# A change to a kernel

A Trainium2 kernel in raw Bass. Each change is traced through the code before it is run; then its result is given, and at the end why.

## The inputs

From the reference program:

~~~python
D_MODEL = 1024
BATCH = 1
SEQ = 256
DEPTH = 2
HEAD_DIM = 64
RET_HEADS = (3 * D_MODEL // 8) // HEAD_DIM
MOBA_HEADS = (3 * D_MODEL // 8) // HEAD_DIM
CONV_GROUPS = (D_MODEL // 4) // HEAD_DIM
RET_WIDTH = RET_HEADS * HEAD_DIM
MOBA_WIDTH = MOBA_HEADS * HEAD_DIM
CONV_WIDTH = CONV_GROUPS * HEAD_DIM
MIX_WIDTH = RET_WIDTH + MOBA_WIDTH + CONV_WIDTH
IN_WIDTH = 4 * RET_WIDTH + 3 * MOBA_WIDTH + 2 * CONV_WIDTH
D_FF = ((8 * D_MODEL // 3 + 255) // 256) * 256
RET_CHUNK = 256
RET_ROT_BASE = 10000.0
MOBA_BLOCK = 256
MOBA_TOPK = 3
MOBA_QBLOCK = 128
ROPE_THETA = 500000.0
ROPE_DIMS = HEAD_DIM // 4
CONV_KERNEL = 31
FFN_RES_WEIGHT = 0.5
EPS = 1e-6
PAD_MULT = 256
ROPE_DIM = HEAD_DIM // 4
Q_BLOCK = 128
NEG_INF = -1e30
RMS_EPS = 1e-6
NSA_HEADS = 4
NSA_CMP_LEN = 32
NSA_CMP_STRIDE = 16
NSA_CMP_HIDDEN = 128
NSA_SEL_LEN = 64
NSA_SEL_TOPK = 16
NSA_WINDOW = 512
NSA_FORCE_SCORE = 1e4
DIL_PATTERNS = ((128, 1), (512, 4), (2048, 16))
DIL_HEADS_PER_GROUP = 2
def setup_inputs(seed=0):
    out = dict(first_inputs(seed))
    for name, value in second_inputs(seed + 1).items():
        if name != "x":
            out[name + "_2"] = value
    return out
def setup_inputs(seed=0):
    import zlib
    import numpy as np
    out = dict(_drawn_inputs(seed))
    spreads = {}
    factors = {'ffn1_norm': 3.795,
     'conv_b': 2.842,
     'conv_ln_g': 5.642,
     'conv_ln_b': 6.081,
     'ffn2_norm': 5.314,
     'final_norm': 2.775,
     'norm_g_2': 3.057,
     'nsa_cmp_pe_2': 7.726}
    for name, (base, spread) in spreads.items():
        noise = np.random.default_rng([zlib.crc32(name.encode()), seed]).standard_normal(out[name].shape)
        drawn = base * np.exp(spread * noise) if base else spread * noise
        out[name] = jnp.asarray(drawn.astype(out[name].dtype))
    for name, factor in factors.items():
        out[name] = (out[name] * factor).astype(out[name].dtype)
    return out
~~~

## The kernel

This version passes the check below. Parts that the changes do not touch are left out, as marked.

~~~python
import concourse.bass as bass
from concourse import mybir
import numpy as np
from contextlib import ExitStack
F32 = mybir.dt.float32
F32R = mybir.dt.float32r
I32 = mybir.dt.int32
ALU = mybir.AluOpType
ACT = mybir.ActivationFunctionType
AX = mybir.AxisListType
P = 128
D = 1024
FF = 2816
# ... lines 14 to 20 stand in the diff
    for name, n in CONST_PARTS:
        out[name] = (at, n)
        at += n
    return out, at
def constants():
    cols, n = const_cols()
    c = np.zeros((P, n), np.float32)
    def put(name, a):
        o, w = cols[name]
        c[:, o:o + w] = np.asarray(a, np.float32).reshape(P, w)
    i = np.arange(P)[:, None]
    j = np.arange(P)[None, :]
    put("ident", np.eye(P))
    put("ones", np.ones((P, P)))
    m = np.zeros((P, 3, 2, P))
    for g, dil in enumerate((1, 4, 16)):
        off = (j >= i) if g == 0 else ((i - j) % dil == 0)
# ... lines 38 to 43 stand in the diff
    f = np.float32
    lg = np.log1p(-np.exp2(f(-5.0) - np.arange(6, dtype=np.float32))).astype(np.float32)
    dec = np.zeros((P, 6, 2 * P), np.float32)
# ... lines 47 to 86 left out
class Weights:
    def __init__(self, A):
        self.A, self.units, self.ada_at = A, [], 0
        ada = [0] * 5 + ADA_BY
        for si, kind in enumerate(SUBS):
# ... lines 92 to 97 left out
            elif kind in ("F1", "F2"):
                b = int(kind[1]) - 1
                W = A["ffn_w_in_2"][l, b]
# ... lines 101 to 112 left out
    def gemm(self, label, W, K, c0, w):
        nk = 4 if w > 256 else 8
        for k0 in range(0, K, nk):
            n = min(nk, K - k0)
            self.units.append(dict(kind="w", label=label, nk=n, w=w, per=2 if w > 256 else 4,
                                   src=[(wview(W, k0, n, c0, w), 0, w)]))
    def ada(self, upto, a, b):
        n = upto - self.ada_at
        for m in range(n):
# ... lines 122 to 124 left out
            W = self.A["ada_w_2"][l]
            self.units.insert(a + (b - a) * (2 * m + 1) // (2 * n) + m, dict(
                kind="a", label=None, nk=4, w=512, q=q, half=half,
                src=[(wview(W, 4 * half, 4, (6 * j + i) * 512, 512), 0, 512)]))
# ... lines 129 to 140 left out
    def mix1(self, l):
        A = self.A
        for n in ORDER1:
            self.gemm(n, A["w_in"][l], 8, *L1CH[n])
        W = A["w_out"][l]
# ... lines 146 to 149 left out
    def mix2(self, l, ada):
        A = self.A
        W = A["mix_w_in_2"][l]
# ... lines 153 to 161 left out
        for k0 in (0, 4):
            for h in range(2):
                self.units.append(dict(kind="w", label="wo2", nk=4, w=512, per=2,
                                       src=[(wview(A["mix_w_out_2"][l], k0, 4, 512 * h, 512), 0, 512)]))
        self.ada(ada, len(self.units) - 20, len(self.units) - 8)
class Memory:
    def __init__(self, nc, ctx):
        self.nc, self.top, self.end = nc, (nc.sbuf_base + 63) // 64 * 64, 0
        cols, NC = const_cols()
        self.cst = self.sb("cst", [P, NC])
        def C(name):
# ... lines 173 to 179 stand in the diff
        self.sin2 = C("sin2").rearrange("p (t f) -> p t f", t=2)
        self.cmpm = C("cmpm").rearrange("p (t n) -> p t n", t=2)
        self.cmp01 = C("cmp01").rearrange("p (t n) -> p t n", t=2)
        sb, at = self.sb, self.at
# ... lines 184 to 222 left out
        self.pt = [sb(f"pt{i}", [P, 768]) for i in range(2)]
        self.ptT = [sb(f"ptT{i}", [P, 768]) for i in range(2)]
        self.ym = sb("ym", [P, 2, D])
        self.small = sb("small", [P, 256])
# ... lines 227 to 231 left out
        self.qk = {n: sb("T" + n, [P, 3, S]) for n in ("rq", "rk")}
# ... lines 233 to 237 left out
        self.mv = sb("mv", [P, 2, 384])
# ... lines 239 to 245 left out
        self.qn = sb("qn", [P, 2, S])
        self.kd = sb("kd", [P, 4, S])
        self.vn = sb("vn", [P, 2, 2, 64])
        self.vd = sb("vd", [P, 2, 384])
        self.vf = sb("vf", [P, 2, 384])
        self.ng = sb("ng", [P, 2, 12])
# ... lines 252 to 263 left out
        ps = [ctx.enter_context(nc.psum_tensor(f"ps{i}", [P, 512], F32))[:, :] for i in range(4)]
        self.s45 = ctx.enter_context(nc.psum_tensor("s45", [P, 1024], F32))
        ps += [self.s45[:, 0:512], self.s45[:, 512:1024]]
        ps += [ctx.enter_context(nc.psum_tensor(f"ps{i}", [P, 512], F32))[:, :] for i in range(6, 8)]
        self.ps = ps
    def at(self, name, shape, dt, at):
        return self.nc.alloc_sbuf_tensor_at(name, shape, dt, offset=at)
    def sb(self, name, shape, dt=F32):
# ... lines 272 to 280 left out
        self.handle, self.engine, self.n, self.at = handle, engine, 0, {}
# ... lines 282 to 288 left out
        self.lo, self.vec = (Sem(sem(n), "DVE") for n in ("s_lo", "s_vec"))
        self.pow = Sem(sem("s_pow"), "POOL")
        self.raw = [Landed(sem(f"s_raw{i}")) for i in range(NR)]
        self.bias = [Landed(sem(f"s_bias{i}")) for i in range(2)]
        self.x = [Landed(sem(f"s_x{i}")) for i in range(2)]
        self.cst0, self.cst, self.rows1, self.rows2, self.misc, self.foxb, self.gain, self.out = (
            Landed(sem(n)) for n in ("s_cst0", "s_cst", "s_rows1", "s_rows2", "s_misc", "s_foxb", "s_gain", "s_out"))
# ... lines 296 to 301 left out
class Order:
# ... lines 303 to 308 left out
        self.free = [None] * 8
# ... lines 310 to 315 left out
        self.pt_free, self.ptT_free, self.zt_free = [None, None], [None, None], [None, None]
# ... lines 317 to 321 left out
    def new(self, sem, name):
        self.ids[name] = self.ids.get(name, 0) + 1
        return sem, (name, self.ids[name])
    def wait_ge(self, *events):
        for ev in events:
            if ev is None or self.count:
                continue
            sem, key = ev
            if sem.engine is None:
                value, at, who = key, key, sem
            else:
                (value, at), who = sem.at[key], sem.engine
            if self.seen.get(who, 0) < at:
                self.e.wait_ge(sem.handle, value)
                self.seen[who] = at
    def then_inc(self, ins, event):
        sem, key = event
        ins.then_inc(sem.handle, 1)
        self.place += 1
        if self.count:
            assert key not in sem.at, key
            sem.n += 1
            sem.at[key] = (sem.n, self.place)
# ... lines 345 to 402 left out
        done = (self.s.act if i >= 4 else self.s.vec, ("ada", q))
        self.sum_mod(q, b)
        self.keep_mod(q, s, i, b, done)
        self.free[b] = (self.s.vec, ("modsum", q)) if i in (2, 3) else done
# ... lines 407 to 438 left out
        done = self.new(self.s.act, "sq")
# ... lines 440 to 444 left out
        done = self.new(self.s.pow, "rr")
# ... lines 446 to 462 left out
        for n, (k, b, tk) in enumerate(p):
# ... lines 464 to 477 left out
        for n, (k, b, tk) in enumerate(p):
# ... lines 479 to 501 left out
        self.free[b] = (self.s.vec, ("scaled", s, 7))
# ... lines 503 to 542 left out
        done = self.new(self.s.vec, "x")
# ... lines 544 to 546 left out
        self.free[b] = self.xr[t, h] = done
    def add_part(self, t, h, b, tok, ga, done):
        pass
    def into_x(self, label, banks2, X, K, ready, ga, nx, hook, start=None, td=None):
        turned, p = nx is None, None
        for h in range(2):
# ... lines 553 to 561 left out
            if h == 0:
                b0 = b
# ... lines 564 to 636 left out
    def gate(self, t, b, w, tg, rs, done):
        pass
# ... lines 639 to 663 left out
    def scores(self, st):
        n = self.nstep
        self.nstep += 1
        st.i = n % 2
        if st.wide:
            st.base, st.bb = 0, (4, 5)
        else:
            st.base, st.bb = 512 * (n % 2), (4 + n % 2,)
        st.w = [w for name in st.need for w in st.rdy[name]] + st.w
# ... lines 673 to 685 stand in the diff
        st.blocks = []
        for sgm in st.segs:
            o = sgm["o"]
            for pi, (q, k, w) in enumerate(sgm["parts"]):
                for kb in range(w // P):
                    st.blocks.append((sgm, o, pi, kb))
                    o += P
        st.turned = {}
# ... lines 694 to 699 left out
                st.turned[i] = tc
        self.pt_free[st.i] = tk
    def turn_part(self, st, r0, n, tk, tc):
# ... lines 703 to 721 stand in the diff
    def job(self, label, done):
        self.jobs.append(dict(label=label, k=0, b=None, done=done))
# ... lines 724 to 738 left out
    def turn_y(self, k, after, pos, dst):
        b = self.next_t()
        tk, th, tl = self.new(self.s.turned, "y"), self.new(self.s.act, "y"), self.new(self.s.vec, "y")
        self.y_part(k, after, pos, dst, b, tk, th, tl)
        self.free[b] = tl
        self.y_turned = tk
# ... lines 745 to 761 stand in the diff
        self.rotate_part(z, cos, sin, n, half, after, done)
        self.rt_free = done
# ... lines 764 to 766 left out
    def heads_in(self, b, tk, zi, rot, rs):
        z = self.m.zt[zi]
        for t in range(2):
            r = self.new(self.s.act, "zin")
            self.rows_part(z[:, t, 0:384], b[t], 384, tk, rs, t, ACT.Copy, self.zt_free[zi], r)
            self.free[b[t]] = r
        if rot is not None:
# ... lines 774 to 782 stand in the diff
        for t in range(2):
            r = self.new(self.s.act, "rows")
            self.rows_part(dst[:, t, 0:w], b[t], w, tk, rs, t, f, None, r)
# ... lines 786 to 789 left out
    def mix1(self, l, nx):
        m, s = self.m, self.s
        rdy = {}
# ... lines 793 to 816 left out
        def q_done(n, zi, rot):
            def done(b, tk):
                r = self.heads_in(b, tk, zi, rot, True)
                def post():
                    rdy[n] = self.heads_out(m.qk[n], zi, r)
                self.posts.append((self.taken, post))
            return done
        def v_done(n, dst, f=ACT.Copy):
# ... lines 825 to 830 left out
        done = {"c": c_done, "mv": v_done("mv", m.mv), "rv": v_done("rv", m.rv), "rg": v_done("rg", m.rg, ACT.Silu)}
        zi = 0
        for n in ORDER1:
            if n not in done:
                done[n] = q_done(n, zi, rope if n[0] == "m" else ret)
                zi = 1 - zi
# ... lines 837 to 844 left out
        steps = []
        for h in range(6):
            lo = 64 * (h % 2)
# ... lines 848 to 854 stand in the diff
        tok = conv["tok"]
        normed = (s.act, ("normed", l))
# ... lines 857 to 881 left out
        heads, read = {}, []
        for h in range(8):
            if h < 6:
                n = self.nstep
                self.nstep += 1
                b, at = 4 + n % 2, h % 4
# ... lines 888 to 891 left out
            if h > 1:
                hh = h - 2
                at, d, t2 = heads[hh]
# ... lines 895 to 919 left out
        self.pt_free = [tk, tk]
# ... lines 921 to 942 left out
    def mix2(self, l, a, nx):
        m, s = self.m, self.s
        rdy, kdr = {}, {}
        cst = (s.cst, 16)
# ... lines 947 to 957 left out
        def n1_done(b, tk):
# ... lines 959 to 967 left out
            def post():
                rdy["qn"], tkq = self.turn_heads(lambda i, t: z[:, t, i * P:(i + 1) * P], 2, m.qn, [rdy["ro"]])
                self.zt_free[0] = tkq
                for j in range(4):
                    b = self.next_t()
                    tk, kdr[j] = self.new(s.turned, "kd"), self.new(s.act, "kd")
                    self.turn_kd(l, j, b, tk, kdr[j])
                    self.free[b] = kdr[j]
# ... lines 976 to 986 stand in the diff
            rdy["dv"] = self.rows_out(m.vd, b, tk, 384, False)
        def fv_done(b, tk):
# ... lines 989 to 1012 left out
        self.job("n0", n0_done)
        self.job("n1", n1_done)
        self.job("dq", q_done("dq", 0, rope2))
        self.job("dk", q_done("dk", 1, rope2))
# ... lines 1017 to 1023 stand in the diff
            self.job("mg", mg_done(i))
        while "qn" not in rdy:
            self.fill()
        self.cmp_blocks(l, kdr)
# ... lines 1028 to 1036 left out
        self.free[b] = (s.act, ("hidT", l))
# ... lines 1038 to 1040 left out
        self.free[b] = (s.vec, ("vbd", l, 3))
# ... lines 1042 to 1049 left out
        self.pt_free[0] = (s.turned, ("cmpp", l))
        self.free[6] = (s.act, ("cmppT", l))
        self.fill()
# ... lines 1053 to 1059 stand in the diff
                lo = 64 * (h % 2)
# ... lines 1061 to 1071 stand in the diff
            for t in range(2):
                st = Step()
                st.wide = t == 1
                w = P * (t + 1)
                parts = []
                for g in range(3):
# ... lines 1078 to 1087 stand in the diff
        ndil = len(steps)
        forgot = {}
        for h in range(6):
            lo = 64 * (h % 2)
            buf = m.zt[h % 2][:, :, :].rearrange("p t n -> p (t n)")
            lb, fm = buf[:, 0:256].rearrange("p (t q) -> p t q", t=2), buf[:, 256:640]
# ... lines 1094 to 1100 stand in the diff
                b = self.next_t()
                st.foxw = forgot[h] = (s.vec, ("fm", l, h, 1))
                self.fox_matrix(l, h, b, lb, fm)
                self.free[b] = forgot[h]
            st.pre, st.need, st.rdy = (pre0, pre1), ("fq", "fk", "fv"), rdy
# ... lines 1106 to 1200 left out
        self.free[5] = (self.s.vec, "cols1")
# ... lines 1202 to 1230 left out
class Tensor(Order):
# ... lines 1232 to 1292 left out
    def spread_rr(self, s, b):
        m = self.m
        self.wait_ge((self.s.vec, ("dg", s)), self.free[b])
        self.then_inc(self.e.matmul(m.ps[b][:, 0:S], m.ones, m.dg[:, :], start=True, stop=True),
# ... lines 1297 to 1305 left out
    def score_part(self, st):
        m = self.m
        self.wait_ge(*[self.free[b] for b in st.bb], *st.w)
        for sgm in st.segs:
# ... lines 1310 to 1313 left out
        self.then_inc(ins, st.scored)
    def turn_part(self, st, r0, n, tk, tc):
        m = self.m
        for i in range(n):
            sgm, o, _, _ = st.blocks[r0 + i]
            self.wait_ge(sgm["exp"], self.free[6])
            ins = self.transpose(m.ps[6][:, i * P:(i + 1) * P], m.pt[st.i][:, o:o + P])
        self.then_inc(ins, tk)
    def value_part(self, st):
        m = self.m
        for sgm in st.segs:
            idx = [i for i, bl in enumerate(st.blocks) if bl[0] is sgm]
            o = st.i * 128 + sgm["t"] * 64
            for n, i in enumerate(idx):
                _, _, pi, kb = st.blocks[i]
# ... lines 1329 to 1331 left out
        self.then_inc(ins, st.valued)
    def y_part(self, k, after, pos, dst, b, tk, th, tl):
        m = self.m
        self.wait_ge(*after, self.free[b])
        for i in range(2):
            for t in range(2):
# ... lines 1338 to 1344 stand in the diff
            for t in range(2):
                ins = self.transpose(m.ps[b][:, i * 256 + t * P:i * 256 + (t + 1) * P], z(b0 + i, t))
        self.then_inc(ins, tk)
# ... lines 1348 to 1367 left out
        ins = e.matmul(m.ps[b][:, 256:384], k[:, P:S], q[:, P:S], start=True, stop=True)
# ... lines 1369 to 1376 left out
    def turn_kd(self, l, j, b, tk, done):
        m = self.m
        self.wait_ge((self.s.vec, ("vn", l)), self.free[b])
# ... lines 1380 to 1386 left out
        ins = e.matmul(m.ps[b][:, 8:14], m.tri[:, 0:P], m.logf[:, 1, :], start=False, stop=True)
# ... lines 1388 to 1408 left out
        ins = e.matmul(m.ps[b][:, 64:128], m.ptT[0][:, 256:384], m.w2d[:, l, 2, :], start=True, stop=True)
        self.then_inc(ins, (s.prod, ("kv", l)))
    def cmp_scores(self, l, qn):
        m = self.m
        for h in (0, 2, 1, 3):
            lo, b = 64 * (h % 2), 4 + h % 2
            self.wait_ge((self.s.vec, ("kc", l)), *qn, self.free[b])
# ... lines 1416 to 1420 left out
    def cmp_turn_p(self, l):
# ... lines 1422 to 1424 left out
        self.then_inc(self.transpose(m.ps[6][:, P:S], m.pt[0][:, P:S]), (self.s.turned, ("cmpp", l)))
# ... lines 1426 to 1436 left out
        ins = e.matmul(m.ps[b][:, 128:256], lb[:, 1, :], m.tri[:, 0:P], start=False, stop=True)
        self.then_inc(ins, (self.s.prod, ("fmx", l, h)))
    def branch(self, j, hs, nk, kpos, br, banks):
        m, s, e, X = self.m, self.s, self.e, self.k.X
# ... lines 1441 to 1451 left out
class Scalar(Order):
    engine = "ACT"
    def begin(self):
        k, m, s, e = self.k, self.m, self.s, self.e
        e.dma_start(m.cst[:, 0:258], k.A["cst"][:, 0:258]).then_inc(s.cst0.handle, 16)
        for i, n in enumerate(("ffn1_norm", "mix_norm", "ffn2_norm")):
            e.dma_start(m.rows1[16 * i:16 * i + 16, :], k.A[n].rearrange("l (k p) -> (l k) p", p=P)).then_inc(s.rows1.handle, 16)
    def setup_parts(self, b):
# ... lines 1460 to 1464 left out
        self.wait_ge((s.vec, "angabs"), (s.cst, 16))
        self.then_inc(e.activation(m.cos1[:, :, :], m.an[2][:, :, :], ACT.Sin, scale=-1.0, bias=m.phalf[:, 1:2]),
# ... lines 1467 to 1471 left out
        ins = self.e.activation(m.wh[j % NH][:, 0:n], m.raw[u % NR][:, k0 * w:k0 * w + n], ACT.Copy)
        self.then_inc(ins, (s.hi, j))
    def split_acc(self, q):
        m, s = self.m, self.s
        self.wait_ge((s.vec, ("mac", q, 7)), (s.prod, ("red", q - 1)) if q else None)
        self.then_inc(self.e.activation(m.ach[:, :], m.acc[q % 2][:, :], ACT.Copy), (s.act, ("ach", q)))
    def keep_mod(self, q, s, i, b, done):
# ... lines 1479 to 1483 left out
        self.then_inc(self.e.activation(m.gaB[s % 2][:, o:o + 512], m.ps[b], ACT.Copy,
                                        scale=1.0 if s % 3 == 1 else 0.5), done)
# ... lines 1486 to 1496 left out
    def v_hi(self, k, b, tk, s, done):
        m = self.m
        self.wait_ge(tk, self.ada[s][3])
        for kk in range(2):
            ins = self.e.activation(m.vT[:, k + kk, :], m.ps[b][:, kk * 256:(kk + 1) * 256], ACT.Copy,
                                    scale=m.Gc[s % 2][:, k + kk:k + kk + 1])
# ... lines 1503 to 1506 left out
        ins = self.e.activation(m.xh[:, k, :], m.vT[:, k, :], ACT.Identity, bias=m.shc[s % 2][:, k:k + 1])
        self.then_inc(ins, (self.s.act, ("shh", s, k)))
    def gate(self, t, b, w, tg, rs, done):
        m = self.m
        self.wait_ge(tg, self.sg_free[t], self.rr_at if rs else None)
        if rs:
            ins = self.e.activation(m.sg[t][:, 0:w], m.ps[b][:, 0:w], ACT.Silu, scale=m.rr[:, t:t + 1])
        else:
            ins = self.e.activation(m.sg[t][:, 0:w], m.ps[b][:, 0:w], ACT.Silu)
        self.then_inc(ins, done)
    def h_part(self, c, i, b, tk, th, tl):
# ... lines 1518 to 1520 left out
        self.then_inc(self.e.activation(m.hTh[:, k:k + 2, :].rearrange("p k s -> p (k s)"), m.ps[b], ACT.Copy), th)
    def score_part(self, st):
# ... lines 1523 to 1530 stand in the diff
        self.wait_ge(tk, self.ptT_free[st.i])
        ins = self.e.activation(m.ptT[st.i][:, r0 * P:(r0 + n) * P], m.ps[6][:, 0:n * P], ACT.Copy)
        self.then_inc(ins, tc)
    def y_part(self, k, after, pos, dst, b, tk, th, tl):
# ... lines 1535 to 1543 stand in the diff
        self.wait_ge(tk, self.rr_at if rs else None, after)
        if rs:
            ins = self.e.activation(dst, m.ps[b][:, 0:w], f, scale=m.rr[:, t:t + 1])
        else:
            ins = self.e.activation(dst, m.ps[b][:, 0:w], f)
        self.then_inc(ins, done)
    def glu(self, b, tk, u):
        m = self.m
        for t in range(2):
            self.wait_ge(tk, self.rr_at, self.zt_free[0])
            self.then_inc(self.e.activation(m.zt[0][:, t, 0:256], m.ps[b[t]][:, 256:512], ACT.Sigmoid,
                                            scale=m.rr[:, t:t + 1]), (self.s.act, ("sigmoid", u[t][1])))
# ... lines 1556 to 1558 left out
        ins = self.e.activation(m.upad[:, :, 30:286], m.ps[b].rearrange("p (c s) -> p c s", c=2), ACT.Copy)
# ... lines 1560 to 1565 left out
    def conv_norm(self, l, i):
        m = self.m
        if i == 7:
            self.wait_ge((self.s.vec, ("cn", l, 6)))
            self.then_inc(self.e.activation(m.ym[:, :, 768:1024], m.yc[:, :, :], ACT.Silu), (self.s.act, ("normed", l)))
# ... lines 1571 to 1575 left out
    def nsa_rows(self, l, after):
        m = self.m
        self.wait_ge((self.s.vec, ("gatesin", l)))
        self.then_inc(self.e.activation(m.ng[:, :, :], m.ng[:, :, :], ACT.Sigmoid), (self.s.act, ("gates", l)))
# ... lines 1580 to 1588 left out
    def fox_rows(self, l, b, t, tk, done):
# ... lines 1590 to 1592 left out
        self.then_inc(self.e.activation(m.logf[:, t, :], m.ps[b][:, 384:390], ACT.Copy), done)
    def fox_forget(self, l, after):
# ... lines 1595 to 1597 left out
        self.then_inc(e.activation(ab, ab, ACT.Exp, scale=-1.0), (s.act, ("fexp", l)))
        self.wait_ge((s.act, ("fexp", l)))
        self.then_inc(e.activation(ab, ab, ACT.Ln, bias=1.0), (s.act, ("flog", l)))
    def cmp_hidden(self, l, kv, b):
        m = self.m
        self.wait_ge((self.s.prod, ("cmp1", l, kv)), self.pt_free[kv])
        self.then_inc(self.e.activation(m.pt[kv][0:15, 512:640], m.ps[b][0:15, 0:P], ACT.Silu), (self.s.act, ("hid", l, kv)))
# ... lines 1605 to 1610 left out
    def cmp_scores(self, l, qn):
        p15 = self.k.p15
        self.wait_ge((self.s.vec, ("cmpc", l)))
        self.then_inc(self.e.activation(p15, p15, ACT.Exp, scale=0.125), (self.s.act, ("cmpe", l)))
    def cmp_turn_p(self, l):
        m = self.m
        self.wait_ge((self.s.turned, ("cmpp", l)))
        self.then_inc(self.e.activation(m.ptT[0][:, 384:640], m.ps[6][:, 0:256], ACT.Copy), (self.s.act, ("cmppT", l)))
# ... lines 1619 to 1625 left out
        g = self.m.gts[:, t, br, 512 * hf:512 * hf + 512]
        self.wait_ge(after)
        self.then_inc(self.e.activation(g, g, ACT.Sigmoid), (self.s.act, ("gated", l, br, hf, t)))
class Vector(Order):
    engine = "DVE"
    def own(self, ins, name):
        ev = self.new(self.s.vec, name)
        self.then_inc(ins, ev)
        return ev
    def begin(self):
        m, s = self.m, self.s
        self.wait_ge((s.turned, "rows1"))
        self.then_inc(self.e.tensor_copy(m.cols1[:, :], m.ps[5][:, 0:104]), (s.vec, "cols1"))
    def setup_parts(self, b):
# ... lines 1640 to 1649 left out
        self.wait_ge((s.vec, "posf"), (s.cst, 16))
        for i in range(2):
            ins = e.tensor_scalar(m.an[0][:, i, :], m.inv, m.posf[:, i:i + 1], None, ALU.mult)
        self.wait_ge(self.own(ins, "turns"))
        magic = 12582912.0
        ins = e.tensor_scalar(a1, a0, float(np.float32(1 / (2 * np.pi))), magic, ALU.mult, ALU.add)
        self.wait_ge(self.own(ins, "turns"))
        ins = e.tensor_scalar(a1, a1, -magic, None, ALU.add)
        self.wait_ge(self.own(ins, "turns"))
# ... lines 1659 to 1661 left out
        for c in (c1, c2, c3):
            ins = e.scalar_tensor_tensor(out=a0, in0=a1, scalar=-c, in1=a0, op0=ALU.mult, op1=ALU.add)
            self.wait_ge(self.own(ins, "turns"))
        pi = float(np.nextafter(np.float32(np.pi), np.float32(0)))
        self.then_inc(e.tensor_scalar(a0, a0, pi, -pi, ALU.min, ALU.max), (s.vec, "angle"))
# ... lines 1667 to 1677 left out
        ins = self.e.tensor_tensor(m.wl[j % NH][:, 0:n], m.raw[u % NR][:, k0 * w:k0 * w + n], hi, ALU.subtract)
# ... lines 1679 to 1684 left out
        ins = self.e.scalar_tensor_tensor(out=a, in0=m.raw[u % NR][:, k * 512:k * 512 + 512], scalar=m.condT[:, kk:kk + 1],
                                          in1=a if kk else m.bt[q % 2][:, :], op0=ALU.mult, op1=ALU.add)
        self.then_inc(ins, (s.vec, ("mac", q, kk)))
    def split_acc(self, q):
        m, s = self.m, self.s
        self.wait_ge((s.act, ("ach", q)))
        self.then_inc(self.e.tensor_tensor(m.acl[:, :], m.acc[q % 2][:, :], m.ach[:, :].bitcast(F32), ALU.subtract),
                      (s.vec, ("acl", q)))
    def keep_mod(self, q, s, i, b, done):
# ... lines 1694 to 1699 left out
        ins = e.tensor_tensor(v, v, m.ident.unsqueeze(1).broadcast_to([P, 4, P]), ALU.mult)
        self.wait_ge(self.own(ins, "picked"))
        if i < 2:
            self.wait_ge(self.col_free[s % 2])
            self.then_inc(e.tensor_reduce(m.shc[s % 2][:, o:o + 4], v, AX.X, ALU.add), done)
            return
        self.then_inc(e.tensor_reduce(m.ms[:, 4:8], v, AX.X, ALU.add), (self.s.vec, ("modsum", q)))
# ... lines 1707 to 1710 left out
    def scale_part(self, summed, done):
        m, e = self.m, self.e
        self.wait_ge(*[self.sq[t, h] for t in range(2) for h in range(2)])
        ins = e.tensor_tensor(m.ms[:, 0:2], m.ssq[:, 0:2], m.ssq[:, 2:4], ALU.add)
        self.wait_ge(self.own(ins, "squares"))
        self.then_inc(e.tensor_scalar(m.ms[:, 2:4], m.ms[:, 0:2], 1.0 / D, EPS, ALU.mult, ALU.add), summed)
# ... lines 1717 to 1727 left out
        ins = self.e.tensor_tensor(m.vT[:, k:k + 2, :], m.ps[b].rearrange("p (k s) -> p k s", k=2),
                                   m.Gc[s % 2][:, k:k + 2].unsqueeze(2).broadcast_to([P, 2, S]), ALU.mult)
# ... lines 1730 to 1744 left out
        ins = self.e.scalar_tensor_tensor(out=m.xl[:, k, :], in0=m.vT[:, k, :], scalar=m.shc[s % 2][:, k:k + 1],
                                          in1=m.xh[:, k, :].bitcast(F32), op0=ALU.add, op1=ALU.subtract)
        self.then_inc(ins, (self.s.vec, ("shl", s, k)))
    def add_part(self, t, h, b, tok, ga, done):
# ... lines 1749 to 1755 left out
        else:
            self.wait_ge(self.ada[ga[0]][4 + h])
            ins = e.tensor_tensor(m.ps[b], m.ps[b], m.gaB[ga[0] % 2][:, h * 512:(h + 1) * 512], ALU.mult)
            self.wait_ge(self.own(ins, "gained"))
# ... lines 1760 to 1772 left out
    def h_part(self, c, i, b, tk, th, tl):
        m = self.m
        k = 4 * c + i
        hi, lo = (a[:, k:k + 2, :].rearrange("p k s -> p (k s)") for a in (m.hTh, m.hTl))
# ... lines 1777 to 1822 stand in the diff
        self.then_inc(self.e.tensor_tensor(lo, self.m.ps[b], hi.bitcast(F32), ALU.subtract), tl)
    def rotate_part(self, z, cos, sin, n, half, after, done):
        m, e = self.m, self.e
        c = cos.unsqueeze(2).broadcast_to([P, 2, n, half])
        s = sin.unsqueeze(2).broadcast_to([P, 2, n, half])
# ... lines 1828 to 1833 left out
        self.wait_ge(self.own(e.tensor_tensor(r[3], x1, s, ALU.mult), "turned"))
        e.tensor_tensor(x1, r[0], r[1], ALU.subtract)
        self.then_inc(e.tensor_tensor(x2, r[2], r[3], ALU.add), done)
# ... lines 1837 to 1845 left out
    def tap(self, l, k, c, after, done):
        m, e = self.m, self.e
        w = m.cols2[:, (2 * l + c) * 31 + k:(2 * l + c) * 31 + k + 1]
        a, src = m.cacc[:, c, :], m.upad[:, c, k:k + 256]
# ... lines 1850 to 1855 left out
    def conv_norm(self, l, i):
# ... lines 1857 to 1871 left out
        if i == 1:
            self.wait_ge(self.own(e.tensor_scalar(s0, s0, 1.0 / 64, None, ALU.mult), "mean"))
# ... lines 1874 to 1876 left out
        elif i == 3:
            self.wait_ge(self.own(e.tensor_reduce(three(s1), z4, AX.X, ALU.add), "var"))
# ... lines 1879 to 1888 left out
    def ret_scores(self, l, h, b, d, after, free, done):
        m, e = self.m, self.e
        self.wait_ge((self.s.prod, ("rets", l, h)), free, (self.s.cst, 16))
        e.tensor_tensor(d[:, 0:256], m.ps[b][:, 0:256], m.decay[:, h, :], ALU.mult)
        self.then_inc(e.tensor_tensor(d[:, 256:384], m.ps[b][:, 256:384], m.decay[:, h, 0:P], ALU.mult), done)
    def ret_norm(self, l, j, read, gate):
# ... lines 1895 to 1899 left out
        self.wait_ge(self.own(e.tensor_tensor(q, y, y, ALU.mult), "squared"))
        ins = e.tensor_reduce(sm0.rearrange("p (t h) -> p t h", t=2), q.rearrange("p t (h e) -> p t h e", e=64), AX.X, ALU.add)
        self.wait_ge(self.own(ins, "summed"))
        self.then_inc(e.tensor_scalar(sm1, sm0, 1.0 / 64, EPS, ALU.mult, ALU.add), (s.vec, ("retms", l, j)))
        self.wait_ge(gate)
        ins = e.tensor_tensor(g, g, y, ALU.mult)
        self.wait_ge(self.own(ins, "gated"), (s.pow, ("retrr", l, j)))
        ins = e.tensor_tensor(q.rearrange("p t (h e) -> p t h e", e=64), g.rearrange("p t (h e) -> p t h e", e=64),
                              sm2.rearrange("p (t h) -> p t h", t=2).unsqueeze(3).broadcast_to([P, 2, 2, 64]), ALU.mult)
        self.then_inc(ins, (s.vec, ("yret", l, j)))
    def nsa_rows(self, l, after):
# ... lines 1911 to 1913 left out
        for j, src in enumerate((z[:, :, 256:320], z[:, :, 320:384], z[:, :, 384:448], z1[:, :, 0:64])):
# ... lines 1915 to 1917 left out
        self.then_inc(e.tensor_copy(m.vn[:, :, 1, :], z1[:, :, 64:128]), (s.vec, ("vn", l)))
        self.then_inc(e.tensor_copy(m.ng[:, :, :], z1[:, :, 128:140]), (s.vec, ("gatesin", l)))
# ... lines 1920 to 1928 left out
        ins = e.tensor_scalar(lf, lf, 0.0, None, ALU.min)
        self.wait_ge(self.own(ins, "least"), (s.act, ("flog", l)))
        self.then_inc(e.tensor_tensor(lf, lf, ab, ALU.subtract), (s.vec, ("lf", l)))
    def fox_sums(self, l, b):
        m, s = self.m, self.s
        self.wait_ge((s.prod, ("fsum", l)))
        src = m.ps[b][:, 0:16].rearrange("p (t n) -> p t n", t=2)[:, :, 0:6]
        self.then_inc(self.e.tensor_copy(m.cq[:, :, :], src), (s.vec, ("cq", l)))
    def cmp_blocks(self, l, kdr):
        m, s, e = self.m, self.s, self.e
        e.memset(m.small[:, 128:192], 0.0)
        for kv in range(2):
            pe = m.cols3[:, (2 * l + kv) * 16:(2 * l + kv) * 16 + 16].unsqueeze(2)
            blk = m.ptT[kv][:, 0:240].rearrange("p (j n) -> p j n", j=16)
            src = m.kd[:, kv, 0:256].rearrange("p (n j b) -> p j n b", b=2, j=8)[:, :, :, 0]
# ... lines 1944 to 2007 left out
        ins = e.scalar_tensor_tensor(out=fm[:, P:3 * P], in0=m.ps[b][:, 0:256], scalar=m.cq[:, 1, h:h + 1], in1=m.causal,
                                     op0=ALU.subtract, op1=ALU.subtract)
# ... lines 2010 to 2013 left out
        done = (s.vec, ("gprod", l, hf, bi, t))
# ... lines 2015 to 2037 left out
        ins = self.e.tensor_tensor(m.rr[:, :], m.ms[:, 2:4], m.phalf[:, 0:1].broadcast_to([P, 2]), ALU.pow)
# ... lines 2039 to 2049 left out
        ins = self.e.tensor_tensor(sm2, sm1, m.phalf[:, 0:1].broadcast_to([P, 4]), ALU.pow)
        self.then_inc(ins, (s.pow, ("retrr", l, j)))
class Sync(Order):
    engine = "SP"
    def begin(self):
        k, m, s, e = self.k, self.m, self.s, self.e
        A, cst = k.A, k.A["cst"]
# ... lines 2057 to 2078 left out
    def load(self, u, after):
# ... lines 2080 to 2085 left out
        for piece in un["src"]:
            src, c0, w = piece[:3]
            k0, k1 = piece[3:] if len(piece) > 3 else (0, un["nk"])
            self.e.dma_start(view[:, k0:k1, c0:c0 + w], src).then_inc(self.s.raw[u % NR].handle, 16)
    def bias_row(self, q, after):
# ... lines 2091 to 2096 left out
        src = self.k.A["ada_b_2"][l:l + 1, o:o + 512]
        self.e.dma_start(self.m.bt[q % 2][0:1, :], src).then_inc(self.s.bias[q % 2].handle, 16)
    def fox_forget(self, l, after):
        self.wait_ge(self.foxb_free)
        src = self.k.A["fox_f_bias_2"][l].partition_broadcast(P)
        self.e.dma_start(self.m.small[:, 208:214], src).then_inc(self.s.foxb.handle, 16)
    def load_w1(self, l, after):
        self.wait_ge(after)
        for kv in range(2):
            dst = self.m.w1b[kv][:, :].rearrange("p (j n) -> p j n", n=128)
            src = self.k.A["nsa_cmp_w1_2"][l, kv].rearrange("(j p) n -> p j n", p=P)
            self.e.dma_start(dst, src).then_inc(self.s.w1[kv].handle, 16)
    def load_gain(self, n):
        self.wait_ge(self.gab_free[0] if n else None)
        src = self.k.A["final_norm_g_2" if n else "final_norm"].partition_broadcast(P)
# ... lines 2112 to 2119 left out
class Kernel:
# ... lines 2121 to 2126 left out
        self.X, self.Y, self.Y1, self.H = (self.parts(*self.halves[n]) for n in ("x", "y", "y1", "h"))
        self.p15 = m.pt[0][:, 0:256].rearrange("p (t h n) -> p t h n", t=2, h=4)[:, :, :, 0:15]
    def parts(self, hi, lo):
# ... lines 2130 to 2156 left out
def kernel(**inputs):
# ... lines 2158 to 2163 left out
    for name, a in given.items():
        arrays[f"in_{name}"] = a
        A[name] = nc.dram_tensor(f"in_{name}", a.shape, mybir.dt.from_np(a.dtype), kind="ExternalInput").ap()
# ... lines 2167 to 2170 left out
~~~

## The check

Each version is built for the chip and then run in the instruction-level simulator with its race detector on. The run must end, and the outputs must be finite and agree with the reference within bounds. A version can fail by a data race, a semaphore race, a deadlock, NaN or inf, wrong values, a read of memory that it has not written, or a refusal by the build. The simulator fills memory that was never written with NaN and refuses most reads of bytes that still belong to an earlier tile.

## Change 1, to the kernel above

~~~diff
--- before.py
+++ after.py
@@ -14,7 +14,7 @@
 S = 256
 NEG = -1e30
 EPS = 1e-6
-CONST_PARTS = [("ident", 128), ("ones", 128), ("phalf", 2), ("masks", 3 * 256), ("causal", 256), ("decay", 6 * 256),
+CONST_PARTS = [("ident", 128), ("ones", 128), ("phalf", 2), ("masks", 3 * 256), ("masks0", 3 * 128), ("causal", 256), ("decay", 6 * 256),
                ("tri", 256), ("cos2", 16), ("sin2", 16), ("inv", 40), ("cmpm", 30), ("cmp01", 30)]
 def const_cols():
     at, out = 0, {}
@@ -38,6 +38,7 @@
         m[:, g, 0] = np.where(off, 0.0, NEG)
         m[:, g, 1] = np.where((j <= i) & ((i - j) % dil == 0), 0.0, NEG)
     put("masks", m)
+    put("masks0", m[:, :, 1])
     cm = np.zeros((P, 2, P))
     cm[:, 1] = np.where(j <= i, 0.0, NEG)
     put("causal", cm)
@@ -173,7 +174,7 @@
             o, w = cols[name]
             return self.cst[:, o:o + w]
         self.ident, self.ones, self.tri, self.phalf = C("ident"), C("ones"), C("tri"), C("phalf")
-        self.masks = C("masks").rearrange("p (g k) -> p g k", g=3)
+        self.masks, self.masks0 = C("masks"), C("masks0")
         self.causal, self.inv = C("causal"), C("inv")
         self.decay = C("decay").rearrange("p (h c) -> p h c", h=6)
         self.cos2 = C("cos2").rearrange("p (t f) -> p t f", t=2)
@@ -673,13 +674,11 @@
         st.scored = self.new(self.s.prod, "score")
         for sgm in st.segs:
             sgm["w"] = sum(w for _, _, w in sgm["parts"])
-            for name in ("sum", "neg", "rec"):
-                sgm[name] = self.new(self.s.vec, name)
-            sgm["max"] = self.new(self.s.vec, "max")
+            sgm["least"] = self.new(self.s.vec, "least")
             sgm["exp"] = self.new(self.s.act, "exp")
         self.score_part(st)
         for b in st.bb:
-            self.free[b] = st.segs[-1]["sum"]
+            self.free[b] = st.segs[-1]["least"]
     def score_part(self, st):
         pass
     def turn(self, st):
@@ -703,19 +702,18 @@
         pass
     def values(self, st):
         st.valued = self.new(self.s.prod, "value")
-        for sgm in st.segs:
-            sgm["out"] = self.new(self.s.vec, "out")
+        st.done = self.new(self.s.vec, "out")
         self.value_part(st)
         self.ptT_free[st.i] = st.valued
-        st.done = self.free[7] = st.segs[-1]["out"]
+        self.free[7] = st.done
     def value_part(self, st):
         pass
-    def pair_step(self, i, qT, kT, v, mask, outf, w, scale=0.125):
+    def pair_step(self, i, qT, kT, v, mask, col, w, scale=-0.125):
         st = Step()
         st.wide = False
         st.segs = [dict(t=0, o=0, parts=[(qT[:, 0:P], kT[:, 0:P], P)], mask=mask[:, P:2 * P] if mask is not None else None),
                    dict(t=1, o=P, parts=[(qT[:, P:S], kT[:, 0:S], S)], mask=mask)]
-        st.v, st.out, st.w, st.fox, st.foxw, st.scale, st.pre = (lambda pi, kb: v(kb)), outf, list(w), None, None, scale, None
+        st.v, st.col, st.w, st.fox, st.foxw, st.scale, st.pre = (lambda pi, kb: v(kb)), col, list(w), None, None, scale, None
         st.need, st.rdy, st.gate = (), None, None
         st.sm = self.m.small[:, 8 * (i % 8):8 * (i % 8) + 8]
         return st
@@ -745,17 +743,17 @@
         return tl
     def y_part(self, k, after, pos, dst, b, tk, th, tl):
         pass
-    def turn_heads(self, z, nb, dst, after):
+    def turn_heads(self, z, nb, dst, after, scale=1.0):
         out = []
         for b0 in range(0, nb, 2):
             b = self.next_t()
             n = min(2, nb - b0)
             tk, r = self.new(self.s.turned, "z"), self.new(self.s.act, "z")
-            self.heads_part(z, b0, n, dst, after, b, tk, r)
+            self.heads_part(z, b0, n, dst, after, scale, b, tk, r)
             self.free[b] = r
             out.append(r)
         return out, tk
-    def heads_part(self, z, b0, n, dst, after, b, tk, r):
+    def heads_part(self, z, b0, n, dst, after, scale, b, tk, r):
         pass
     def rotate(self, z, cos, sin, n, half, after):
         done = self.new(self.s.vec, "rot")
@@ -774,9 +772,9 @@
             cos, sin, half, w = rot
             r = self.rotate(z[:, :, 0:384].rearrange("p t (n f) -> p t n f", f=64), cos, sin, 6, half, [r, w])
         return r
-    def heads_out(self, dst, zi, after):
+    def heads_out(self, dst, zi, after, scale=1.0):
         z = self.m.zt[zi]
-        d, tk = self.turn_heads(lambda i, t: z[:, t, i * P:(i + 1) * P], 3, dst, [after])
+        d, tk = self.turn_heads(lambda i, t: z[:, t, i * P:(i + 1) * P], 3, dst, [after], scale)
         self.zt_free[zi] = tk
         return d
     def rows_out(self, dst, b, tk, w, rs, f=ACT.Copy):
@@ -848,7 +846,7 @@
             steps.append(self.pair_step(
                 h, m.qk["mq"][lo:lo + 64, h // 2, :], m.qk["mk"][lo:lo + 64, h // 2, :],
                 lambda kb, h=h: m.mv[:, kb, 64 * h:64 * h + 64], m.causal,
-                lambda t, h=h: m.ym[:, t, 384 + 64 * h:448 + 64 * h], rdy["mq"] + rdy["mk"] + rdy["mv"]))
+                384 + 64 * h, rdy["mq"] + rdy["mk"] + rdy["mv"]))
         self.attention(steps, step_fill)
         ymoba = steps[-1].done
         taps(31)
@@ -976,11 +974,11 @@
                 self.pt_free = [tk, tk]
             self.posts.append((self.taken, post))
         rope2 = (m.cos2, m.sin2, 8, cst)
-        def q_done(n, zi, rot):
+        def q_done(n, zi, rot, scale=1.0):
             def done(b, tk):
                 r = self.heads_in(b, tk, zi, rot, False)
                 def post():
-                    rdy[n] = self.heads_out(m.qk[n], zi, r)
+                    rdy[n] = self.heads_out(m.qk[n], zi, r, scale)
                 self.posts.append((self.taken, post))
             return done
         def dv_done(b, tk):
@@ -1017,7 +1015,7 @@
         for _ in range(6):
             self.fill()
         self.job("dv", dv_done)
-        self.job("fq", q_done("fq", 0, None))
+        self.job("fq", q_done("fq", 0, None, -0.125))
         self.job("fk", q_done("fk", 1, None))
         self.job("fv", fv_done)
         for i in range(6):
@@ -1053,7 +1051,6 @@
         self.cmp_values(l, rdy["gates"])
         self.ptT_free = [(s.prod, ("cmpv", l))] * 2
         self.free[7] = (s.vec, ("cmpy", l, 1))
-        ycur = {(t, h): (s.vec, ("cmpy", l, t)) for t in range(2) for h in range(4)}
         steps = []
         for which in range(2):
             for h in range(4):
@@ -1061,11 +1058,9 @@
                 st = self.pair_step(
                     len(steps), m.qn[lo:lo + 64, h // 2, :], m.kd[lo:lo + 64, 2 + which, :],
                     lambda kb, which=which: m.vn[:, kb, which, :], m.causal,
-                    lambda t, h=h: m.ym[:, t, 64 * h:64 * h + 64],
-                    rdy["qn"] + [kdr[2 + which], rdy["vn"]])
-                st.gate = lambda t, h=h, which=which: m.ng[:, t, 3 * h + 1 + which:3 * h + 2 + which]
-                st.before = lambda t, h=h: ycur[t, h]
-                st.after = lambda t, ev, h=h: ycur.update({(t, h): ev})
+                    64 * h, rdy["qn"] + [kdr[2 + which], rdy["vn"]])
+                st.gate = m.ng[:, :, 3 * h + 1 + which]
+                st.before = (lambda st=steps[h]: st.done) if which else (lambda: (s.vec, ("cmpy", l, 1)))
                 steps.append(st)
         nnsa = len(steps)
         for h in range(2):
@@ -1078,10 +1073,10 @@
                     hh = 2 * g + h
                     lo = 64 * (hh % 2)
                     parts.append((m.qk["dq"][lo:lo + 64, hh // 2, t * P:(t + 1) * P], m.qk["dk"][lo:lo + 64, hh // 2, 0:w], w))
-                st.segs = [dict(t=t, o=0, parts=parts, mask=m.masks[:, :, P:2 * P] if t == 0 else m.masks)]
+                st.segs = [dict(t=t, o=0, parts=parts, mask=m.masks if t else m.masks0)]
                 st.v = lambda pi, kb, h=h: m.vd[:, kb, 64 * (2 * pi + h):64 * (2 * pi + h) + 64]
-                st.out = lambda t, h=h: m.ym[:, t, 256 + 64 * h:320 + 64 * h]
-                st.w, st.fox, st.foxw, st.scale, st.pre, st.gate = [], None, None, 0.125, None, None
+                st.col = 256 + 64 * h
+                st.w, st.fox, st.foxw, st.scale, st.pre, st.gate = [], None, None, -0.125, None, None
                 st.need, st.rdy = ("dq", "dk", "dv"), rdy
                 st.sm = m.small[:, 8 * (len(steps) % 8):8 * (len(steps) % 8) + 8]
                 steps.append(st)
@@ -1094,7 +1089,7 @@
             st = self.pair_step(
                 len(steps), m.qk["fq"][lo:lo + 64, h // 2, :], m.qk["fk"][lo:lo + 64, h // 2, :],
                 lambda kb, h=h: m.vf[:, kb, 64 * h:64 * h + 64], None,
-                lambda t, h=h: m.ym[:, t, 384 + 64 * h:448 + 64 * h], [], scale=1.0)
+                384 + 64 * h, [], scale=1.0)
             def pre0(st, h=h, lb=lb):
                 self.fox_spread(l, h, lb, forgot[h - 2] if h > 1 else self.zt_free[h])
             def pre1(st, h=h, lb=lb, fm=fm):
@@ -1338,7 +1333,7 @@
                 ins = self.transpose(m.ps[b][:, i * 256 + t * P:i * 256 + (t + 1) * P],
                                      m.ym[:, t, k[i] * P:(k[i] + 1) * P])
         self.then_inc(ins, tk)
-    def heads_part(self, z, b0, n, dst, after, b, tk, r):
+    def heads_part(self, z, b0, n, dst, after, scale, b, tk, r):
         m = self.m
         self.wait_ge(*after, self.free[b])
         for i in range(n):
@@ -1523,8 +1518,8 @@
         m = self.m
         for sgm in st.segs:
             t, d = sgm["t"], m.pt[st.i][:, sgm["o"]:sgm["o"] + sgm["w"]]
-            self.wait_ge(sgm["neg"])
-            self.then_inc(self.e.activation(d, d, ACT.Exp, bias=st.sm[:, 2 + t:3 + t], scale=st.scale,
+            self.wait_ge(sgm["least"])
+            self.then_inc(self.e.activation(d, d, ACT.Exp, bias=st.sm[:, t:t + 1], scale=-1.0,
                                             accum_out=st.sm[:, 4 + t:5 + t]), sgm["exp"])
     def turn_part(self, st, r0, n, tk, tc):
         m = self.m
@@ -1535,9 +1530,10 @@
         hi = self.k.halves[dst][0][:, pos:pos + 2, :].rearrange("p k s -> p (k s)")
         self.wait_ge(tk)
         self.then_inc(self.e.activation(hi, self.m.ps[b], ACT.Copy), th)
-    def heads_part(self, z, b0, n, dst, after, b, tk, r):
+    def heads_part(self, z, b0, n, dst, after, scale, b, tk, r):
         self.wait_ge(tk)
-        ins = self.e.activation(dst[:, b0:b0 + n, :].rearrange("p k s -> p (k s)"), self.m.ps[b][:, 0:n * 256], ACT.Copy)
+        ins = self.e.activation(dst[:, b0:b0 + n, :].rearrange("p k s -> p (k s)"), self.m.ps[b][:, 0:n * 256], ACT.Copy,
+                                scale=scale)
         self.then_inc(ins, r)
     def rows_part(self, dst, b, w, tk, rs, t, f, after, done):
         m = self.m
@@ -1777,46 +1773,37 @@
         self.wait_ge(th)
         self.then_inc(self.e.tensor_tensor(lo, m.ps[b], hi.bitcast(F32), ALU.subtract), tl)
     def score_part(self, st):
-        m, e = self.m, self.e
+        m = self.m
         for sgm in st.segs:
             o, w, t = sgm["o"], sgm["w"], sgm["t"]
-            d, src = m.pt[st.i][:, o:o + w], m.s45[:, st.base + o:st.base + o + w]
-            mx, neg = st.sm[:, t:t + 1], st.sm[:, 2 + t:3 + t]
-            self.wait_ge(st.scored, self.pt_free[st.i], (self.s.cst, 16))
-            if st.fox is None and len(sgm["mask"].shape) == 2:
-                ins = e.tensor_tensor_reduce(d, src, sgm["mask"], 1.0, -3e38, ALU.add, ALU.max, mx)
-                self.then_inc(ins, sgm["sum"])
-                self.wait_ge(sgm["sum"])
-            else:
-                if st.fox is None:
-                    n = sgm["mask"].shape[2]
-                    ins = e.tensor_tensor(d.rearrange("p (g k) -> p g k", k=n), src.rearrange("p (g k) -> p g k", k=n),
-                                          sgm["mask"], ALU.add)
-                else:
-                    self.wait_ge(st.foxw)
-                    ins = e.scalar_tensor_tensor(out=d, in0=src, scalar=0.125, in1=st.fox(t), op0=ALU.mult, op1=ALU.subtract)
-                self.then_inc(ins, sgm["sum"])
-                self.wait_ge(sgm["sum"])
-                self.then_inc(e.tensor_reduce(mx, d, AX.X, ALU.max), sgm["max"])
-                self.wait_ge(sgm["max"])
-            self.then_inc(e.tensor_scalar(neg, mx, -st.scale, None, ALU.mult), sgm["neg"])
-            self.wait_ge(sgm["exp"])
-            self.then_inc(e.reciprocal(st.sm[:, 6 + t:7 + t], st.sm[:, 4 + t:5 + t]), sgm["rec"])
+            self.wait_ge(st.scored, self.pt_free[st.i], (self.s.cst, 16), st.foxw)
+            ins = self.e.tensor_tensor_reduce(m.pt[st.i][:, o:o + w], m.s45[:, st.base + o:st.base + o + w],
+                                              sgm["mask"] if st.fox is None else st.fox(t), st.scale, 3e38,
+                                              ALU.add, ALU.min, st.sm[:, t:t + 1])
+            self.then_inc(ins, sgm["least"])
     def value_part(self, st):
         m, e = self.m, self.e
-        for sgm in st.segs:
-            t = sgm["t"]
-            r, at = st.sm[:, 6 + t:7 + t], st.i * 128 + t * 64
-            o = m.ps[7][:, at:at + 64]
-            self.wait_ge(st.valued, sgm["rec"])
-            if st.gate is None:
-                self.then_inc(e.tensor_scalar(st.out(t), o, r, None, ALU.mult), sgm["out"])
-                continue
-            f = m.small[:, 80 + t:81 + t]
-            self.wait_ge(self.own(e.tensor_tensor(f, r, st.gate(t), ALU.mult), "weight"), st.before(t))
-            ins = e.scalar_tensor_tensor(out=st.out(t), in0=o, scalar=f, in1=st.out(t), op0=ALU.mult, op1=ALU.add)
-            self.then_inc(ins, sgm["out"])
-            st.after(t, sgm["out"])
+        at, c = st.i * 128, slice(st.col, st.col + 64)
+        t0, n = st.segs[0]["t"], len(st.segs)
+        r = st.sm[:, 6:6 + n]
+        self.wait_ge(st.segs[-1]["exp"])
+        ins = e.reciprocal(r, st.sm[:, 4 + t0:4 + t0 + n])
+        self.wait_ge(self.own(ins, "inverse"))
+        if n == 1:
+            self.wait_ge(st.valued)
+            ins = e.tensor_scalar(m.ym[:, t0, c], m.ps[7][:, at + 64 * t0:at + 64 * t0 + 64], r, None, ALU.mult)
+        elif st.gate is None:
+            self.wait_ge(st.valued)
+            ins = e.tensor_tensor(m.ym[:, :, c], m.ps[7][:, at:at + 128].rearrange("p (t e) -> p t e", t=2),
+                                  r.unsqueeze(2).broadcast_to([P, 2, 64]), ALU.mult)
+        else:
+            f = m.small[:, 80:82]
+            self.wait_ge(self.own(e.tensor_tensor(f, st.gate, r, ALU.mult), "weight"), st.before(), st.valued)
+            for t in range(2):
+                y = m.ym[:, t, c]
+                ins = e.scalar_tensor_tensor(out=y, in0=m.ps[7][:, at + 64 * t:at + 64 * t + 64], scalar=f[:, t:t + 1], in1=y,
+                                             op0=ALU.mult, op1=ALU.add)
+        self.then_inc(ins, st.done)
     def y_part(self, k, after, pos, dst, b, tk, th, tl):
         hi, lo = (a[:, pos:pos + 2, :].rearrange("p k s -> p (k s)") for a in self.k.halves[dst])
         self.wait_ge(th)
~~~

### Trace

1. The diff, in order.
   - `CONST_PARTS`, `constants`, `Memory`: adds `masks0`, 384 fp32 columns (1536 bytes a partition) after `masks`; `m.masks` becomes flat [P, 768].
   - `scores`: events `sum`, `neg`, `rec` and `max` give way to one `least`; banks 4/5 are freed by it.
   - `values`: one `st.done` per step replaces the `out` event of each segment; it frees bank 7.
   - `pair_step`: `outf` becomes a column of `ym`; the default scale becomes -0.125.
   - `turn_heads`, `heads_part`, `heads_out`, `q_done`: a `scale` argument, -0.125 for `fq` only.
   - `mix2`: `ycur` and `st.after` go; `st.gate` becomes [P, 2]; `st.before` takes no argument.
   - Dilated steps: `st.col`, flat masks, scale -0.125.
   - ACT `score_part`: waits on `least`, bias `sm[t]`, scale -1.0.
   - DVE `score_part`: one `tensor_tensor_reduce` per segment. DVE `value_part`: reciprocal moved here, both halves of an ungated pair in one multiply.

2. Constants. `m` has shape [P, 3, 2, P], so `m[:, :, 1]` is [P, 3, P], and `put` reshapes it to [P, 384] with group g at 128g. The old t=0 view was `m.masks[:, :, P:2 * P]`, the same numbers. For t=1 the flat `m.masks` holds group g at 256g, which matches the three parts of w=256. Do earlier columns move? `ident`, `ones`, `phalf` stay at 0..257, so `m.cst[:, 0:258]` on the ACT queue is unchanged. The load of the rest is left out (from line 2057). DVE waits for `(self.s.cst, 16)` before the masks. The space total cannot be formed; growth is 1.5 KiB.

3. Arithmetic, plain steps. With `st.scale` as the factor on the sum, d = -0.125(s + mask). An allowed cell gives -s/8 and a masked one about +1.25e29. The minimum, from 3e38, is least = -max(s/8). ACT computes exp(-d + least) = exp(s/8 - max). A masked cell gives exp of a huge negative number, 0. Is any row wholly masked? The diagonal j = i is allowed in `causal` and in each diagonal dilated block, so least is finite. Would the factor apply before the mask is added? The old call used 1.0, which hides the point. In that case masked cells would win the minimum. The argument's place after both inputs reads as a factor on the result; the Trainium skill does not say. This stays a residual risk.

4. Arithmetic, forget heads. `fq` is copied as -0.125q, so PSUM holds -s/8. `fm` is built with `op0=ALU.subtract, op1=ALU.subtract` against `m.causal`, so a masked cell is about +1e30. The old score was s/8 - fm; now d = (-s/8 + fm) * 1.0, its exact negative, since these steps pass `scale=1.0`. Scaling by a power of two is exact. `fk` and the other heads keep scale 1.0. The `qn` call to `turn_heads` has four arguments and takes the default. Base, Tensor and Scalar `heads_part` share the new signature. `keep_mod` already gives ACT.Copy a scale.

5. Operand legality. Source `m.s45` is the only PSUM tensor input, and mask or fm is in SBUF; the PSUM page's limit of one PSUM tensor input on VectorE holds. Output `m.pt` is fp32 in SBUF. Widths: pair segments are 128 and 256, masks `mask[:, P:2 * P]` and 256; dilated are 384 and 768, masks 384 and 768. The forget operand was already passed as a 2-D `in1` beside the same `d`.

6. Score semaphores. For step n: PE increments `scored`; DVE waits for it and for `pt_free`, then each segment increments `least`. ACT waits for that segment's `least` and increments `exp`. Banks 4/5 are freed by the last `least`, whose count follows both PSUM reads in DVE order. A wide step frees both 4 and 5. The transposes wait `sgm["exp"]` before `pt` is turned.

7. Does losing DVE's wait for `exp` inside `score_part` expose the `sm` slots? Slots are `8 * (i % 8)`. Steps 0 and 8 share columns 0..7. Step 8's `least` overwrites the bias ACT reads for step 0, but `value_part` of step 0 waits `st.segs[-1]["exp"]` on DVE first. Step 8's ACT `accum_out` overwrites column 4, which step 0's reciprocal reads; ACT waits step 8's `least`, a later count on the same DVE semaphore than `inverse`. Both close provided values(0) is issued before scores(8). The attention loop is left out, but there are only two `pt`/`ptT` buffers, so eight steps of lead cannot be carried.

8. Value part, pair: t0=0, n=2, reciprocal of columns 4..5 into 6..7. Waiting on the second `exp` covers the first, because both count on `s.act` and the second is later. Wide t=1: t0=1, n=1, reads column 5, writes 6, and 6 is used as `r`. Dilated t=0 reads column 4. No unwritten column is read. `self.own(ins, "inverse")` is waited before `r` is used, which satisfies the VectorE page's warning that DRAIN does not make a same-engine read-after-write safe.

9. Bank 7. Step n reads columns 128(n%2) onward, 128 wide, after `st.valued`, which PE increments after both segments. `self.free[7] = st.done` is assigned after the call, so the next step's PE writes see the prior `done`. PE's wait itself is in omitted lines 1329-1331. The multiply shapes agree: [P, 2, 64] from PSUM, broadcast r, and `m.ym[:, :, c]`.

10. Gated steps. `m.ng[:, :, 3 * h + 1 + which]` is [P, 2], as are r and f. f is waited as `weight`. For step n+1 f is rewritten after waiting `inverse`, a count past `done` of step n, so both earlier reads of f are finished. The two accumulating instructions write different t; the first lacks an increment, but `done` sits on the later one of a strict FIFO engine.

11. Old y. For which=0 `before` waits `("cmpy", l, 1)`; is t=0 covered? `self.free[7]` already takes the t=1 event as the last. For which=1 `steps[h]` is bound at once by the default argument; at that moment `steps` has at least four entries, and entry h is the selected branch of the same head. Its `done` exists four steps later. No late-binding fault remains.

12. Could DVE wait in a cycle? `value_part` waits exp(n), then valued(n); valued needs turned, which needs exp, which needs least, all earlier in DVE's stream. Nothing in that chain needs the moved reciprocal. Uses of removed names in omitted lines cannot be judged; none appears in the printed lines.

13. Fox buffers. `fm` for h+2 overwrites the matrix read by head h's reduce; both are DVE instructions in queue order, and `exp` waits of head h's values fall between if its values precede it. The omitted loop decides the exact place.

14. Weighing. No certain failure follows from the printed lines. The riskiest new access is `accum_out` and bias sharing rotated slots without the old wait, closed by `self.wait_ge(st.segs[-1]["exp"])` and the `inverse` count. Remaining doubts are the factor's place in the fused reduce, 1.5 KiB of space and omitted users of old events. The forecast is a pass.

Verdict before the run: it passes the check (chance of passing: 79 in 100).

### Result

The version read memory that it had not written, or went out of bounds.

~~~text
RuntimeError: Attempt to read data for sbuf tensor pt1_106 (id: 63) accessed memory that's potentially conflicting with
  - hTh_87 (line 271, 
~~~

## Trying a fix

The message names a read of `pt1_106`, id 63, whose bytes still belong to `hTh_87`; line 271 belongs to the `hTh` entry, and the rest is cut. `new` numbers events by name alone, separately for each engine. Vector's printed `self.wait_ge(self.own(ins, "least"), (s.act, ("flog", l)))` draws a number from name `least` on DVE only. The change's `sgm["least"] = self.new(self.s.vec, "least")` uses the same name on every engine. After the forget rows, DVE signals number k+1 where ACT and PE wait for k, so ACT's `Exp` is released by the preceding event and can read `pt` before the fused reduce writes it. PE's bank waits shift likewise. The repair must give the step event its own name; changing the shared creation line leaves the forget code alone. `inverse` and `weight` collide with no printed shared name.

~~~diff
--- before.py
+++ after.py
@@ -675,5 +675,5 @@
         for sgm in st.segs:
             sgm["w"] = sum(w for _, _, w in sgm["parts"])
-            sgm["least"] = self.new(self.s.vec, "least")
+            sgm["least"] = self.new(self.s.vec, "rowmin")
             sgm["exp"] = self.new(self.s.act, "exp")
         self.score_part(st)
~~~

With `rowmin` created only in `scores`, every engine gives a segment the same number, so ACT waits for its own reduce and PE for the true last read of banks 4 and 5. No increment or byte is added. A left-out use of `rowmin` is improbable. The early read may have hidden a wrong place of the factor in `tensor_tensor_reduce`, or a value outside the bounds. Those doubts are smaller than the evidence for the name clash. Chance of passing: 90 in 100.

The patched version passed the check.

The pass confirms the name clash and the cure: each wait of ACT and PE again resolves to the reduce it names. Nothing of the change is given up. "The repair must give the step event its own name" is too strong: renaming the event in `self.own(ins, "least")` would also separate the counts. That no left-out line uses `rowmin` was a guess. The patched version was not run on a chip.

## Why change 1 failed

The rule comes from the printed `new`: a key is a name and a count kept in each engine's `Order`, so every engine has to draw a shared name equally often. A private draw through `own` breaks that. Before the change the steps used `sum`, `neg`, `rec` and `max`, which no printed `own` call uses. A chip would be harmed too: the Trainium skill's architecture page says engines synchronize only through semaphores, so ACT could read stale scores and bias.

The trace in hindsight. Step 6 went wrong: "ACT waits for that segment's `least`". Its "Banks 4/5 are freed by the last `least`" fails in the same way for PE. It assumed that one name gives one key on every engine. A search of the printed lines for the new name would have shown the collision.

Step 12 searched only for removed names, and its "exp, which needs least" is false after the forget rows. Step 7's reason has the same hole: ACT's wait for step 8's `least` can resolve to an earlier event. Its conclusion survives if step 0's reciprocal comes before that earlier event too, which the two `pt` buffers make likely. Step 14's "No certain failure follows from the printed lines" is false, because both uses of the name are printed, and so its forecast of a pass was wrong.

Step 3's doubt about the factor's place is settled for the simulator, since the patched version keeps that call and passes.

To carry over. When a change adds an event whose key is a name plus a per-engine count, search for every other use of that name, above all in a helper that only one engine runs: one extra count there shifts every later wait for that name on the other engines.
